# A change to a kernel

A Trainium2 kernel in raw Bass. Each change is traced through the code before it is run; then its result is given, and at the end why.

## The inputs

From the reference program:

~~~python
D_MODEL = 1024
BATCH = 1
SEQ = 256
DEPTH = 1
HEAD_DIM = 64
N_HEADS_FOX = 8
N_HEADS_DIL = 8
D_FOX = N_HEADS_FOX * HEAD_DIM
D_DIL = N_HEADS_DIL * HEAD_DIM
D_MIX = D_FOX + D_DIL
D_PROJ = 3 * D_FOX + 3 * D_DIL + N_HEADS_FOX
DIL_PATTERNS = ((128, 1), (512, 4), (2048, 16))
BLOCK = 128
ROPE_THETA = 10000.0
N_GROUPS = 4
EXPERTS_PER_GROUP = 8
N_EXPERTS = N_GROUPS * EXPERTS_PER_GROUP
TOP_K_INNER = 2
D_EXPERT = 512
EPS = 1e-6
NEG = -1e30
FORGET_BIAS_INIT = 3.0
DEPTH_2 = 2
GRID_W = 64
CTX_LEN = 256
N_DIFF_HEADS = 6
DIFF_HEAD_DIM = 64
DIFF_V_DIM = 2 * DIFF_HEAD_DIM
N_FOURIER_GROUPS = 4
FOURIER_GROUP_DIM = 64
ATTN_QK_W = N_DIFF_HEADS * 2 * DIFF_HEAD_DIM
ATTN_V_W = N_DIFF_HEADS * DIFF_V_DIM
FOURIER_W = N_FOURIER_GROUPS * FOURIER_GROUP_DIM
EVEN_IN_W = 2 * ATTN_QK_W + ATTN_V_W + FOURIER_W
EVEN_MIX_W = ATTN_V_W + FOURIER_W
CONV_K = 3
N_EXPERTS_2 = 16
EC_CAPACITY_FACTOR = 2
D_EXPERT_2 = 1024
ROPE_BASE = 10000.0
Q_BLOCK = 128
N_ODD = DEPTH_2 // 2
def setup_inputs(seed=0):
    out = dict(first_inputs(seed))
    for name, value in second_inputs(seed + 1).items():
        if name != "x":
            out[name + "_2"] = value
    return out
def setup_inputs(seed=0):
    import zlib
    import numpy as np
    out = dict(_drawn_inputs(seed))
    spreads = {}
    factors = {'q_norm_fox': 4.823,
     'k_norm_fox': 3.163,
     'q_norm_dil': 2.936,
     'k_norm_dil': 3.381,
     'out_norm_fox': 2.724,
     'out_norm_dil': 3.616,
     'b_router_group': 8.0,
     'b_router_expert': 4.656,
     'norm_mix_2': 5.848,
     'norm_ffn_2': 6.842,
     'attn_q_norm_2': 8.0,
     'attn_k_norm_2': 8.0,
     'lam_q1_2': 3.204,
     'lam_k1_2': 3.01,
     'lam_q2_2': 4.155,
     'lam_k2_2': 3.607,
     'attn_subln_2': 8.0}
    for name, (base, spread) in spreads.items():
        noise = np.random.default_rng([zlib.crc32(name.encode()), seed]).standard_normal(out[name].shape)
        drawn = base * np.exp(spread * noise) if base else spread * noise
        out[name] = __import__('jax').numpy.asarray(drawn.astype(out[name].dtype))
    for name, factor in factors.items():
        out[name] = (out[name] * factor).astype(out[name].dtype)
    return out
~~~

## The kernel

This version passes the check below. Parts that the changes do not touch are left out, as marked.

~~~python
from contextlib import ExitStack
import numpy as np
import concourse.bass as bass
from concourse import mybir
F32 = mybir.dt.float32
I32 = mybir.dt.int32
ALU = mybir.AluOpType
ACT = mybir.ActivationFunctionType
AX = mybir.AxisListType
P = 128
S = 256
T = S // P
D = 1024
KD = D // P
NC = 512
HD = 64
EPS = 1e-6
NEG = -1e30
SLOTS = 6
C = 32
E1, E2 = 32, 16
EP = 16
G1 = 4
# ... lines 24 to 30 left out
        self.first, self.done0, self.k0 = first, done0, k0
        self.scale, self.shift, self.gate = scale, shift, gate
# ... lines 33 to 84 left out
    items, at = [], {}
# ... lines 86 to 111 left out
def transformer_blocks(nc, x, ctx_in, w_in, w_out, w_gate, w_up, w_down, ada_w, ada_b, attn_w_in, attn_w_out,
                       conv_w_in, conv_w_out, moe_w_gate, moe_w_up, moe_w_down, router, const_in, cols_in, rows_in, out,
                       stop=None):
    items, ITEM = plan_items()
    stack = ExitStack()
    with stack:
        def sb(name, shape, dt=F32):
            return stack.enter_context(nc.sbuf_tensor(name, shape, dt))
        def sem(name):
            return stack.enter_context(nc.semaphore(name))
        bank = [stack.enter_context(nc.psum_tensor(f"bank{i}", [P, NC], F32)) for i in range(8)]
        ring = [sb(f"ring{i}", [P, KD, NC]) for i in range(SLOTS)]
# ... lines 124 to 128 left out
        xn = sb("xn", [P, T, D])
        hT = sb("hT", [P, KD, S])
        gate_rows = sb("gate_rows", [P, 2, 2, D])
        mod = sb("mod", [P, 2, 4, KD])
        mod_ctx = sb("mod_ctx", [P, 2, KD])
        condT = sb("condT", [P, KD, 32])
        zero_col = sb("zero_col", [P, 1])
        minus_half = sb("minus_half", [P, 8])
# ... lines 137 to 157 left out
        def col(name):
            return cols[:, COLS.index(name), :]
        ident = const("ident")
        arrived = [sem(f"arrived{i}") for i in range(SLOTS)]
# ... lines 162 to 168 stand in the diff
        def wait_item(pe, i):
            pe.wait_ge(arrived[i % SLOTS], 16 * (i // SLOTS + 1))
        x_loaded, const_loaded, ctx_loaded = sem("x_loaded"), sem("const_loaded"), sem("ctx_loaded")
        dve_chain, act_chain, pool_chain = sem("dve_chain"), sem("act_chain"), sem("pool_chain")
        chain_at = {"dve": 0, "act": 0, "pool": 0}
        def dve_step(ins):
            chain_at["dve"] += 1
            ins.then_inc(dve_chain, 1)
            nc.vector.wait_ge(dve_chain, chain_at["dve"])
        sums_ready, roots_done = sem("sums_ready"), sem("roots_done")
        chain_at["sums"] = chain_at["roots"] = 0
        def rooted(ins, sums, n):
            dve_step(ins)
            chain_at["sums"] += 1
            nc.vector.tensor_scalar(sums, sums, n * EPS, None, ALU.add).then_inc(sums_ready, 1)
            nc.vector.wait_ge(roots_done, chain_at["sums"])
        def root_pool(dst, src):
            chain_at["roots"] += 1
            nc.gpsimd.wait_ge(sums_ready, chain_at["roots"])
            nc.gpsimd.tensor_tensor(dst, src, minus_half[:, 0:src.shape[1]], ALU.pow).then_inc(roots_done, 1)
        def pool_step(ins):
# ... lines 190 to 261 stand in the diff
            if s == 0:
                pe.wait_ge(cond_done, 2)
                pe.wait_ge(fg_z, 1)
            elif s == 6:
                pe.wait_ge(fy_c, 1)
            else:
                pe.wait_ge(ada_used, s)
            for n in range(2):
# ... lines 270 to 275 left out
                last.then_inc(item_done, 1)
        def ada_rows_act(s):
            if s:
                nc.scalar.wait_ge(ada_sums, s)
            for n in range(2):
                nc.scalar.wait_ge(item_done, done_at[ITEM["ada", s] + n])
                nc.scalar.activation(ada_R[:, n * NC:(n + 1) * NC], AB[n][:, :], ACT.Copy).then_inc(ada_rows, 1)
# ... lines 283 to 292 left out
        def ada_use_dve(s):
# ... lines 294 to 306 left out
            for n, (dst, c) in enumerate(both):
                ins = nc.vector.tensor_tensor(dst, sums[:, c, :], col(f"b{l}{sec}"), ALU.add)
                if sec % 3 == 1:
                    dve_step(ins)
                    gain = col(f"norm_mix{l}" if sec < 3 else f"norm_ffn{l}")
                    ins = nc.vector.scalar_tensor_tensor(dst, dst, 1.0, gain, ALU.add, ALU.mult)
            ins.then_inc(ada_used, 1)
        def heads(name, units, sq, qn, tmp, first_ready):
# ... lines 315 to 343 left out
                    last = nc.tensor.matmul(bank[u % NB][:, 0:n], un["lhs"][:, k, :], ring[un["item"] % SLOTS][:, k, a:a + n],
                                            start=(k == 0), stop=(k == KD - 1))
# ... lines 346 to 363 left out
            def post_dve(u):
# ... lines 365 to 375 left out
                ins = nc.vector.tensor_tensor(view(qn[:, q % 2, 0:n]), view(bank[u % NB][:, 0:n]),
# ... lines 377 to 380 left out
                for m, gain in un["gains"]:
                    sl = slice(at * HD, (at + m) * HD)
                    ins = nc.vector.tensor_tensor(view(sq[:, q % 2, sl]), view(qn[:, q % 2, sl]),
# ... lines 384 to 386 left out
            def rope_pool(u):
# ... lines 388 to 398 left out
                src, dst = sq[:, q % 2, 0:n], qn[:, q % 2, 0:n]
# ... lines 400 to 402 left out
                for j in range(np_):
                    for a in range(2):
                        lo, so = (2 * j + a) * half, (2 * j + 1 - a) * half
                        ins = nc.gpsimd.tensor_tensor(view(tmp[:, 0:n])[:, :, lo:lo + half], view(src)[:, :, so:so + half],
# ... lines 407 to 410 left out
            def tr_heads_pe(u):
# ... lines 412 to 415 left out
                if un["rope"]:
                    pe.wait_ge(rot, nrot[u])
                    src = qn[:, q % 2, :]
                else:
                    pe.wait_ge(qgs, q + 1)
                    src = sq[:, q % 2, :]
# ... lines 422 to 426 left out
            def put_act(u):
# ... lines 428 to 431 left out
                nc.scalar.wait_ge(trs, q + 1)
                for a, m, dst in un["put"]:
                    ins = nc.scalar.activation(dst, TR[q % 2][:, a * P:(a + m) * P].rearrange("p (m q) -> p m q", q=P), ACT.Copy)
# ... lines 435 to 467 stand in the diff
        kT = [carve(4, S) for _ in range(2)]
        vv = [carve(T, NC) for _ in range(2)]
        bias1 = carve(8, S)
        bias0 = hT[:, 0:4, :].rearrange("p a b -> p (a b)").rearrange("p (h k) -> p h k", k=P)
        temps_at = arena_at[0]
        sq1, qn1, tmp1 = carve(2, NC), carve(2, NC), carve(NC)
# ... lines 474 to 479 left out
        units1 = []
        for c, name in enumerate(CHUNKS1):
            for t in range(T):
                un = dict(item=ITEM["proj1", c], lhs=hT[:, :, t * P:(t + 1) * P], cols=(0, NC))
                br = 0 if name[1] == "a" else 1
                if name[0] == "v":
                    un.update(kind="v", put=[((0, NC), vv[br][:, t, :])])
                else:
                    dst = (qT if name[0] == "q" else kT)[br]
# ... lines 489 to 495 stand in the diff
            for s_, v in hT_ready(0):
                nc.tensor.wait_ge(s_, v)
            for k in range(KD):
                last = nc.tensor.matmul(FG, router_sb[:, k, 68:76], hT[:, k, :], start=(k == 0), stop=(k == KD - 1))
            last.then_inc(fg_mm, 1)
# ... lines 501 to 504 left out
        def forget_act():
            nc.scalar.wait_ge(fg_z, 1)
            nc.scalar.activation(fa[0:8, :], fa[0:8, :], ACT.Exp, scale=-1.0).then_inc(act_chain, 1)
            nc.scalar.wait_ge(act_chain, 1)
            nc.scalar.activation(fa[0:8, :], fa[0:8, :], ACT.Ln, bias=const("ones")[0:8, 0:1]).then_inc(fg_ln, 1)
        def forget_sum_dve():
# ... lines 511 to 516 left out
            nc.vector.tensor_tensor_scan(fn[0:8, :], fa[0:8, :], fz[0:8, :], 0.0, ALU.mult, ALU.add).then_inc(fg_c, 1)
# ... lines 518 to 532 left out
        def bias_dve():
            for n, (b, t, h0, nh) in enumerate(BIAS):
                nc.vector.wait_ge(cb_mm, n + 1)
                w = P * (t + 1)
                dst = (bias1 if t else bias0)[:, h0:h0 + nh, :]
# ... lines 538 to 540 left out
        at_o, at_q, at_n = sem("at_out"), sem("at_outsq"), sem("at_normed")
# ... lines 542 to 607 left out
        def out1_act(g):
# ... lines 609 to 612 left out
            nc.scalar.activation(sq_junk[:, :], xn[:, t, br * NC:(br + 1) * NC], ACT.Square,
                                 accum_out=small[:, 104 + g:105 + g]).then_inc(at_q, 1)
        def out1_norm_dve(g):
            dve = nc.vector
            t, br, _ = att1[8 * g]
            sl = xn[:, t, br * NC:(br + 1) * NC]
# ... lines 619 to 621 left out
            nc.vector.tensor_scalar(sl, sl, r, float(NC) ** 0.5, ALU.mult, ALU.mult).then_inc(at_n, 1)
        def out1_pool(g):
            root_pool(small[:, 108 + g:109 + g], small[:, 104 + g:105 + g])
        LAST1 = len(att1) - 1
        def steps1():
# ... lines 627 to 634 left out
            for u in range(LAST1 + 4):
                if u <= LAST1:
# ... lines 637 to 642 stand in the diff
                        yield "out", (u - 3) // 8
                if u % 5 == 2 and s < 6:
                    yield "ada_mm", s
                if u % 5 == 4 and s < 6:
                    yield "ada_sum", s
                    s += 1
# ... lines 649 to 659 stand in the diff
                    ada_sum_pe(i)
                elif what == "tr":
                    h1["tr_pe"](i)
                elif what == "bias":
                    bias_pe()
                elif what == "scores":
                    scores_pe(i)
                elif what == "turn":
# ... lines 668 to 679 stand in the diff
                    h1["post_act"](i)
                elif what == "ada_mm":
                    ada_rows_act(i)
                elif what == "tr":
                    h1["put_act"](i)
                elif what == "scores":
# ... lines 686 to 695 stand in the diff
                    h1["post_dve"](i)
                    if i == 1:
# ... lines 698 to 704 left out
                elif what == "turn":
                    copy_dve(i)
# ... lines 707 to 713 stand in the diff
            for u in range(len(units1)):
                h1["rope_pool"](u)
# ... lines 716 to 727 left out
        rankm, comb = carve(T, E1), carve(T, E1)
        r_temps = [carve(T, E1) for _ in range(6)]
        logits = carve(T, G1 + E1)
# ... lines 731 to 741 stand in the diff
            last.then_inc(lg_mm, 1)
        def bc(a, *shape):
# ... lines 744 to 755 left out
        def route1_dve():
# ... lines 757 to 762 left out
            v.tensor_tensor(zg, logits[:, :, 0:G1], bc(gmax.unsqueeze(2), T, G1), ALU.subtract).then_inc(rt_dve, 1)
# ... lines 764 to 796 left out
            nc.tensor.matmul(R[:, 0:E1], const("before"), one_a[:, 0, :], start=True, stop=True)
            nc.tensor.matmul(R[:, E1:2 * E1], const("ones"), one_a[:, 0, :], start=True, stop=False)
            nc.tensor.matmul(R[:, E1:2 * E1], const("before"), one_a[:, 1, :], start=False, stop=True)
# ... lines 800 to 941 left out
        def expert_down_pe(M, k, e, r):
# ... lines 943 to 948 left out
            if M.nd == 1:
                w = wait_moe_item(pe, M, place_down(M, e, 0), r, k)[:, :, :].rearrange("p a b -> p (a b)").rearrange("p (k n) -> p k n", n=D)
# ... lines 951 to 963 left out
        def expert_back_pe(M, k, e, r):
            pe = nc.tensor
# ... lines 966 to 974 stand in the diff
                                     start=True, stop=True).then_inc(M.y, 1)
        def copy_up(M, k, e, hf, r, up):
            eng = nc.scalar if up == 0 or M.gate is not None else nc.vector
# ... lines 978 to 981 left out
            dst = (up_s if up else gate_s)[:, q % 2, :]
            if up == 0 or M.gate is not None:
                nc.scalar.activation(dst, bank[up][:, :], ACT.Copy).then_inc(M.u_copied if up else M.g_copied, 1)
            else:
                nc.vector.tensor_copy(dst, bank[up][:, :]).then_inc(M.u_copied, 1)
        def copy_wT_act(M, k, e, r):
# ... lines 988 to 990 left out
            nc.scalar.activation(wselT[:, e % 2, :], bank[7][:, 0:S], ACT.Copy).then_inc(M.wT, 1)
# ... lines 992 to 1005 left out
        def copy_z(M, k, e, n, r):
# ... lines 1007 to 1010 left out
            dst, src = z_s[:, n * NC:(n + 1) * NC], bank[3 + n][:, :]
            if M.gate is not None:
                nc.vector.tensor_tensor(dst, src, M.gate[:, n * NC:(n + 1) * NC], ALU.mult).then_inc(M.z1 if n else M.z0, 1)
            elif n == 0:
                nc.scalar.activation(dst, src, ACT.Copy).then_inc(M.z0, 1)
# ... lines 1016 to 1024 stand in the diff
        def expert_pe(M, k, e, r):
            expert_up_pe(M, k, e, r)
# ... lines 1027 to 1073 left out
        def all_experts(eng, step, M, k, between=None):
            step(M, k, 0, 0)
            step(M, k, 1, 0)
            if between:
                between()
            with eng.Fori(0, EP // 2 - 1) as r:
                step(M, k, 2, r)
                step(M, k, 3, r)
# ... lines 1082 to 1107 left out
        def load_expert(M, k, e, r, src, free):
            def put(i, rows_):
                free(M, k, i, r)
                slot = (M.first + i) % SLOTS
                nc.sync.dma_start(ring[slot][:, :, :].rearrange("p a b -> p (a b)").rearrange("p (k n) -> p k n", n=rows_.shape[2]),
                                  rows_).then_inc(M.arrived[slot], 16)
            if e < EP:
                x = (r * 2) + e
                for hf in range(M.nf):
                    for up in range(2):
                        put(place_up(M, e, hf, up), src(up, x, hf))
            if e:
                x = (r * 2) + (e - 1)
                for n in range(M.nd):
                    put(place_down(M, e - 1, n), src(2, x, n))
        def pass_sp(M, k, src, free):
            all_experts(nc.sync, lambda M, k, e, r: load_expert(M, k, e, r, src, free), M, k)
            load_expert(M, k, EP, 0, src, free)
        def free_in_pass(M, k, i, r):
            nc.sync.wait_ge(M.done, nth(M.done0 + i + 1 - SLOTS, M.per, r, k - M.k0))
        def src1(half):
            def src(what, x, n):
                if what == 2:
# ... lines 1131 to 1133 left out
        def src2(l):
            def src(what, x, n):
# ... lines 1136 to 1139 left out
        M1 = Mixture(kind1, 1, 1, *main, ITEM["moe", 0], done_at[ITEM["moe", 0]] - 1, 0, col("norm_ffn"), None, None)
        MX = Mixture(kind1, 1, 1, [sem(f"more_arrived{i}") for i in range(SLOTS)], sem("more_item_done"), 0, 0, 2, col("norm_ffn"), None, None)
        shifted = sem("slots_shifted")
# ... lines 1143 to 1162 left out
        M2 = [Mixture(kind2, 2, 2, *main, ITEM["moe", 1 + l], done_at[ITEM["moe", 1 + l]] - 1, l, mod[:, l, 3, :], mod[:, l, 2, :],
# ... lines 1164 to 1166 left out
        DV = 2 * HD
# ... lines 1168 to 1173 left out
        ctxT = carve(KD, S)
        temps2_at = arena_at[0]
        sq2, qn2, tmp2 = carve(2, NC), carve(2, NC), carve(NC)
# ... lines 1177 to 1185 left out
        units2 = []
        for n in range(5):
            for t in range(T):
# ... lines 1189 to 1191 left out
                elif n == 1:
                    un.update(gains=[(4, q_row), (4, k_row)],
                              put=[(0, 2, block(qT2[:, 4:6, :], t)), (2, 2, block(kT2[:, 0:2, :], t))])
# ... lines 1195 to 1200 left out
            for t in range(T):
# ... lines 1202 to 1208 left out
                else:
                    w = (NC, AW - NC)[n - 3]
                    un.update(kind="v", cols=(0, w), put=[((0, w), v2[:, T + t, (n - 3) * NC:(n - 3) * NC + w])])
# ... lines 1212 to 1218 stand in the diff
            pe = nc.tensor
            i = ITEM["proj2"] + 4
# ... lines 1221 to 1224 left out
            last.then_inc(item_done, 1)
# ... lines 1226 to 1256 left out
        a2_t, a2_c, a2_v, a2_o, a2_q, a2_n = (sem("a2_" + n) for n in ("turned", "copied", "values", "out", "outsq", "normed"))
# ... lines 1258 to 1270 left out
            dve_step(v.tensor_scalar(cols[0:AW // KD, COLS.index("subln"), :], cols[0:AW // KD, COLS.index("subln"), :],
                                     (1.0 - LAM_INIT) * float(DV) ** 0.5, None, ALU.mult))
# ... lines 1273 to 1308 left out
        def first2_act(u):
# ... lines 1310 to 1313 left out
            nc.scalar.activation(mixw[:, u % 2, :], pr2[:, 2 * (u % 2), :], ACT.Copy,
                                 scale=r2[:, 2 * (u % 2):2 * (u % 2) + 1]).then_inc(a2_p, 1)
# ... lines 1316 to 1345 left out
        def out2_dve(t):
# ... lines 1347 to 1349 left out
            for n, (h0, nh) in enumerate(((0, 4), (4, 2))):
                dst = xn[:, t, h0 * DV:(h0 + nh) * DV]
# ... lines 1352 to 1356 left out
            v.tensor_tensor(o, o, r6.unsqueeze(2).broadcast_to([P, NH2, DV]), ALU.mult).then_inc(a2_o, 1)
        L2 = len(att2) - 1
        def steps2():
# ... lines 1360 to 1367 left out
            for u in range(L2 + 4):
                if u <= L2:
                    yield "scores", u
                if 1 <= u <= L2 + 1:
# ... lines 1372 to 1377 stand in the diff
                        yield "out", (u - 3) // NH2
                if u % 2 == 0 and s < 12:
                    yield "ada_mm", s
                if u % 2 == 1 and s < 12:
# ... lines 1382 to 1392 stand in the diff
                elif what == "fourier":
                    fourier_pe()
                elif what == "scores":
# ... lines 1396 to 1398 left out
                elif what == "values":
                    values2_pe(i)
                elif what == "ada_mm":
# ... lines 1402 to 1418 stand in the diff
                elif what == "fourier":
                    fourier_act()
                elif what == "scores":
                    exp2_act(i)
                elif what == "mix":
                    first2_act(i)
                elif what == "turn":
# ... lines 1426 to 1441 stand in the diff
                    recip2_dve(i)
                elif what == "mix":
                    mix2_dve(i)
                elif what == "out":
# ... lines 1446 to 1452 stand in the diff
            norm_pool(3)
            for what, i in steps2():
                if what == "proj":
# ... lines 1456 to 1462 left out
        mix3 = carve(KD, S)
        c_copied, z_done, cv_done, mix_done = sem("c_copied"), sem("z_done"), sem("conv_done"), sem("mix_done")
        def odd_banks(i):
# ... lines 1466 to 1472 stand in the diff
                it = ITEM["proj3"] + i
                wait_item(pe, it)
                if i >= 3:
# ... lines 1476 to 1479 left out
                    else:
                        pe.wait_ge(mix_done, 4)
                for b in range(4):
                    for k in range(KD):
                        last = nc.tensor.matmul(odd_banks(i)[b // 2][:, (b % 2) * S:(b % 2 + 1) * S],
# ... lines 1485 to 1494 stand in the diff
                if n:
                    nc.scalar.wait_ge(z_done, 4)
                for b in range(2):
                    last = nc.scalar.activation(cg[:, 2 * b:2 * b + 2, :], odd_banks(i)[b][:, :].rearrange("p (a s) -> p a s", a=2), ACT.Copy)
                last.then_inc(c_copied, 1)
# ... lines 1500 to 1506 stand in the diff
                i = 3 * n
                v.wait_ge(item_done, done_at[ITEM["proj3"] + i + 1])
                v.wait_ge(c_copied, n + 1)
# ... lines 1510 to 1513 left out
                for j in range(3):
                    for b in range(4):
# ... lines 1516 to 1519 left out
                        else:
                            ins = v.scalar_tensor_tensor(conv[:, c, :], zp[:, c, j:j + S], w, conv[:, c, :], ALU.mult, ALU.add)
                        ins.then_inc(cv_done, 1)
                    v.wait_ge(cv_done, 12 * n + 4 * (j + 1))
                v.wait_ge(item_done, done_at[ITEM["proj3"] + i + 2])
                for b in range(4):
                    c = 4 * n + b
                    v.tensor_tensor(mix3[:, c, :], conv[:, c, :], odd_banks(i + 2)[b // 2][:, (b % 2) * S:(b % 2 + 1) * S],
                                    ALU.mult).then_inc(mix_done, 1)
# ... lines 1529 to 1532 left out
        def _(sp):
# ... lines 1534 to 1540 left out
            def load(a, b):
                for i in range(a, b):
# ... lines 1543 to 1545 left out
                    src, c = (ada_w[what[1]], what[2]) if what[0] == "ada" else (big[what[0]], what[1])
# ... lines 1547 to 1584 left out
        def _(act):
            act.wait_ge(setup_done, 1)
            act.wait_ge(const_loaded, 16 * 4)
            for c, name in enumerate(("c", "c_ctx")):
                nc.scalar.activation(condT[:, :, c], col(name), ACT.Silu).then_inc(cond_done, 1)
            for l in range(2):
# ... lines 1591 to 1610 stand in the diff
        def _(dve):
            dve.wait_ge(setup_done, 1)
            dve.wait_ge(const_loaded, 16 * 4)
# ... lines 1614 to 1652 stand in the diff
        "conv_w_in_2", "conv_w_out_2", "moe_w_gate_2", "moe_w_up_2", "moe_w_down_2"]
def layout(inputs):
# ... lines 1655 to 1679 left out
def kernel(**inputs):
# ... lines 1681 to 1685 left out
    args = [nc.dram_tensor(f"in_{n}", a.shape, mybir.dt.from_np(a.dtype), kind="ExternalInput").ap() for n, a in arrays.items()]
# ... lines 1687 to 1690 left out
~~~

## The check

Each version is built for the chip and then run in the instruction-level simulator with its race detector on. The run must end, and the outputs must be finite and agree with the reference within bounds. A version can fail by a data race, a semaphore race, a deadlock, NaN or inf, wrong values, a read of memory that it has not written, or a refusal by the build. The simulator fills memory that was never written with NaN and refuses most reads of bytes that still belong to an earlier tile.

## Change 1, to the kernel above

~~~diff
--- before.py
+++ after.py
@@ -162,7 +162,7 @@
         item_done = sem("item_done")
         done_at, released, n_done = {}, {}, 0
         for i in range(len(items)):
-            if not (items[i][0] in ("w_in", "attn_w_in") and i != ITEM["proj2"] + 4):
+            if items[i][0] not in ("w_in", "attn_w_in", "w_out", "attn_w_out", "conv_w_out") or i == ITEM["proj2"] + 4:
                 n_done += 1
                 done_at[i] = n_done
                 released[i] = (item_done, n_done)
@@ -190,72 +190,72 @@
             chain_at["pool"] += 1
             ins.then_inc(pool_chain, 1)
             nc.gpsimd.wait_ge(pool_chain, chain_at["pool"])
-        sq_done, norm_sums, norm_roots = sem("sq_done"), sem("norm_sums"), sem("norm_roots")
-        xn_done = sem("xn_done")
+        sq_done, norm_roots, xn_done = ([sem(f"{n}{t}") for t in range(T)] for n in ("sq_done", "norm_roots", "xn_done"))
         tr_done, hT_act, hT_dve = sem("tr_done"), sem("hT_act"), sem("hT_dve")
         ss = small[:, 0:2]
         rs = small[:, 2:4]
         TR = [bank[6], bank[7]]
+        AB = [bank[4], bank[5]]
         def norm_act(j, src, i, ready):
             act = nc.scalar
             for s, v in ready:
                 act.wait_ge(s, v)
             if i:
-                act.wait_ge(tr_done, 4 * i)
-            nc.scalar.activation(xn[:, 0, :], src[:, 0, :], ACT.Square, accum_out=ss[:, 0:1]).then_inc(sq_done, 1)
-            act.wait_ge(norm_roots, j + 1)
-            nc.scalar.activation(xn[:, 0, :], src[:, 0, :], ACT.Copy, scale=rs[:, 0:1]).then_inc(xn_done, 1)
+                act.wait_ge(tr_done, 4 * i - 2)
+            nc.scalar.activation(xn[:, 0, :], src[:, 0, :], ACT.Square, accum_out=ss[:, 0:1]).then_inc(sq_done[0], 1)
+            act.wait_ge(norm_roots[0], j + 1)
+            nc.scalar.activation(xn[:, 0, :], src[:, 0, :], ACT.Copy, scale=rs[:, 0:1]).then_inc(xn_done[0], 1)
         def norm_dve(j, src, i, ready):
             dve = nc.vector
             for s, v in ready:
                 dve.wait_ge(s, v)
             if i:
                 dve.wait_ge(tr_done, 4 * i)
-            dve_step(nc.vector.tensor_tensor_reduce(out=xn[:, 1, :], in0=src[:, 1, :], in1=src[:, 1, :], scale=1.0, scalar=0.0,
-                                                    op0=ALU.mult, op1=ALU.add, accum_out=ss[:, 1:2]))
-            dve.wait_ge(sq_done, j + 1)
-            nc.vector.tensor_scalar(ss, ss, 1.0 / D, EPS, ALU.mult, ALU.add).then_inc(norm_sums, 1)
-            dve.wait_ge(norm_roots, j + 1)
-            nc.vector.tensor_scalar(xn[:, 1, :], src[:, 1, :], rs[:, 1:2], None, ALU.mult).then_inc(xn_done, 1)
+            nc.vector.tensor_tensor_reduce(out=xn[:, 1, :], in0=src[:, 1, :], in1=src[:, 1, :], scale=1.0, scalar=0.0,
+                                           op0=ALU.mult, op1=ALU.add, accum_out=ss[:, 1:2]).then_inc(sq_done[1], 1)
+            dve.wait_ge(norm_roots[1], j + 1)
+            nc.vector.tensor_scalar(xn[:, 1, :], src[:, 1, :], rs[:, 1:2], None, ALU.mult).then_inc(xn_done[1], 1)
         def norm_pool(j):
-            nc.gpsimd.wait_ge(norm_sums, j + 1)
-            nc.gpsimd.tensor_tensor(rs, ss, minus_half[:, 0:T], ALU.pow).then_inc(norm_roots, 1)
-        def tr_pe(i, ready):
+            for t in range(T):
+                nc.gpsimd.wait_ge(sq_done[t], j + 1)
+                pool_step(nc.gpsimd.tensor_scalar(ss[:, t:t + 1], ss[:, t:t + 1], 1.0 / D, EPS, ALU.mult, ALU.add))
+                nc.gpsimd.tensor_tensor(rs[:, t:t + 1], ss[:, t:t + 1], minus_half[:, 0:1], ALU.pow).then_inc(norm_roots[t], 1)
+        def xn_ready(j, t):
+            return [(xn_done[t], j + 1)]
+        def tr_pe(i, t, ready, banks=TR):
             pe = nc.tensor
             for s, v in ready:
                 pe.wait_ge(s, v)
-            for kp in range(4):
-                n = 2 * i + kp // 2
-                if n:
-                    pe.wait_ge(hT_dve if kp % 2 else hT_act, n)
-                for kk in range(2):
-                    for t in range(T):
-                        last = nc.tensor.transpose(TR[kp % 2][:, kk * S + t * P:kk * S + (t + 1) * P],
-                                                   xn[:, t, 2 * kp + kk::KD], ident)
+            for b in range(2):
+                if 2 * i + t:
+                    pe.wait_ge((hT_act, hT_dve)[b], 2 * i + t)
+                for kk in range(4):
+                    last = nc.tensor.transpose(banks[b][:, kk * P:(kk + 1) * P], xn[:, t, 4 * b + kk::KD], ident)
                 last.then_inc(tr_done, 1)
-        def tr_act(i, dst, scale, shift):
-            for kp in (0, 2):
-                nc.scalar.wait_ge(tr_done, 4 * i + kp + 1)
-                for kk in range(2):
-                    k = 2 * kp + kk
-                    bias = zero_col[:, 0:1] if shift is None else shift[:, k:k + 1]
-                    last = nc.scalar.activation(dst[:, k, :], TR[0][:, kk * S:(kk + 1) * S], ACT.Identity, bias=bias,
-                                                scale=scale[:, k:k + 1])
-                last.then_inc(hT_act, 1)
-        def tr_dve(i, dst, scale, shift):
-            for kp in (1, 3):
-                nc.vector.wait_ge(tr_done, 4 * i + kp + 1)
-                for kk in range(2):
-                    k = 2 * kp + kk
-                    bias = zero_col[:, 0:1] if shift is None else shift[:, k:k + 1]
-                    last = nc.vector.tensor_scalar(dst[:, k, :], TR[1][:, kk * S:(kk + 1) * S], scale[:, k:k + 1], bias,
-                                                   ALU.mult, ALU.add)
-                last.then_inc(hT_dve, 1)
-        def hT_ready(i):
-            return [(hT_act, 2 * (i + 1)), (hT_dve, 2 * (i + 1))]
+        def tr_act(i, t, dst, scale, shift, banks=TR):
+            nc.scalar.wait_ge(tr_done, 4 * i + 2 * t + 1)
+            for k in range(4):
+                bias = zero_col[:, 0:1] if shift is None else shift[:, k:k + 1]
+                last = nc.scalar.activation(dst[:, k, t * P:(t + 1) * P], banks[0][:, k * P:(k + 1) * P], ACT.Identity, bias=bias,
+                                            scale=scale[:, k:k + 1])
+            last.then_inc(hT_act, 1)
+        def tr_dve(i, t, dst, scale, shift, banks=TR):
+            nc.vector.wait_ge(tr_done, 4 * i + 2 * t + 2)
+            for k in range(4, KD):
+                bias = zero_col[:, 0:1] if shift is None else shift[:, k:k + 1]
+                last = nc.vector.tensor_scalar(dst[:, k, t * P:(t + 1) * P], banks[1][:, (k - 4) * P:(k - 3) * P], scale[:, k:k + 1], bias,
+                                               ALU.mult, ALU.add)
+            last.then_inc(hT_dve, 1)
+        def both_act(i, *args):
+            for t in range(T):
+                tr_act(i, t, *args)
+        def both_dve(i, *args):
+            for t in range(T):
+                tr_dve(i, t, *args)
+        def hT_ready(i, t=T - 1):
+            return [(hT_act, 2 * i + t + 1), (hT_dve, 2 * i + t + 1)]
         setup_done, cond_done, gate_loaded = sem("setup_done"), sem("cond_done"), sem("gate_loaded")
         ada_rows, ada_sums, ada_used = sem("ada_rows"), sem("ada_sums"), sem("ada_used")
-        AB = [bank[4], bank[5]]
         ada_R = hT[:, 4:8, :].rearrange("p a b -> p (a b)")
         def ada_mm_pe(s):
             pe = nc.tensor
@@ -435,33 +435,37 @@
                 ins.then_inc(put_, 1)
             return dict(proj_pe=proj_pe, post_act=post_act, post_dve=post_dve, rope_pool=rope_pool, tr_pe=tr_heads_pe,
                         put_act=put_act, done=[(put_, len(qk)), (vput, len(vs))], put=put_)
-        out_added = sem("out_added")
+        out_mm, out_added = sem("out_mm"), sem("out_added")
         out_scaled = arena[:, ARENA - NC:ARENA]
-        def out_pe(o, lhs, ready):
+        for o in range(3):
+            for n in range(2):
+                released[ITEM["out", o] + n] = (out_mm, 4 * o + 2 + n + 1)
+        def out_pe(o, t, lhs, ready):
             pe = nc.tensor
             for s, v in ready:
                 pe.wait_ge(s, v)
             for n in range(2):
                 i = ITEM["out", o] + n
                 wait_item(pe, i)
-                for t in range(T):
-                    for k in range(KD):
-                        last = nc.tensor.matmul(bank[2 * n + t][:, :], lhs[:, k, t * P:(t + 1) * P], ring[i % SLOTS][:, k, :],
-                                                start=(k == 0), stop=(k == KD - 1))
-                last.then_inc(item_done, 1)
+                for k in range(KD):
+                    last = nc.tensor.matmul(bank[2 * t + n][:, :], lhs[:, k, t * P:(t + 1) * P], ring[i % SLOTS][:, k, :],
+                                            start=(k == 0), stop=(k == KD - 1))
+                last.then_inc(out_mm, 1)
         def out_dve(o, gate):
             dve = nc.vector
-            for n in range(2):
-                dve.wait_ge(item_done, done_at[ITEM["out", o] + n])
-                sl = slice(n * NC, (n + 1) * NC)
-                for t in range(T):
-                    src = bank[2 * n + t][:, :]
+            for t in range(T):
+                for n in range(2):
+                    dve.wait_ge(out_mm, 4 * o + 2 * t + n + 1)
+                    sl = slice(n * NC, (n + 1) * NC)
+                    src = bank[2 * t + n][:, :]
                     if gate is not None:
                         dve_step(nc.vector.tensor_tensor(out_scaled[:, :], src, gate[:, sl], ALU.mult))
                         src = out_scaled[:, :]
                     ins = nc.vector.tensor_tensor(h[:, t, sl], h[:, t, sl], src, ALU.add)
                     ins.then_inc(out_added, 1)
-                    dve.wait_ge(out_added, 4 * o + 2 * n + t + 1)
+                    dve.wait_ge(out_added, 4 * o + 2 * t + n + 1)
+        def out_ready(o, t):
+            return [(out_added, 4 * o + 2 * t + 2)]
         arena_at[0] = 0
         sq_junk = carve(NC)
         qT = [carve(4, S) for _ in range(2)]
@@ -489,7 +493,8 @@
                     un.update(kind="qk", gains=[(8, row(name[0] + ("_fox" if br == 0 else "_dil")))],
                               rope=rope_of(rope1, t) if br else None, put=[(0, 4, dst[:, :, t * P:(t + 1) * P])])
                 units1.append(un)
-        h1 = heads("h1", units1, sq1, qn1, tmp1, hT_ready(0))
+        units1[1]["ready"] = hT_ready(0)
+        h1 = heads("h1", units1, sq1, qn1, tmp1, hT_ready(0, 0))
         fg_mm, fg_z, fg_ln, fg_c = sem("fg_mm"), sem("fg_z"), sem("fg_ln"), sem("fg_c")
         FG = bank[5][0:8, 0:S]
         def forget_pe():
@@ -637,6 +642,8 @@
                     yield "scores", u
                 if 2 <= u <= LAST1 + 2:
                     yield "turn", u - 2
+                if u == LAST1 + 3:
+                    yield "first", 0
                 if u >= 3:
                     yield "values", u - 3
                     if (u - 3) % 8 == 7:
@@ -649,11 +656,15 @@
         def block1_pe():
             pe = nc.tensor
             pe.wait_ge(const_loaded, 16 * 4)
-            tr_pe(0, [(xn_done, 2)])
-            forget_pe()
+            tr_pe(0, 0, xn_ready(0, 0))
             for what, i in steps1():
                 if what == "proj":
+                    if i == 1:
+                        tr_pe(0, 1, xn_ready(0, 1))
+                        forget_pe()
                     h1["proj_pe"](i)
+                elif what == "first":
+                    tr_pe(1, 0, [(at_n, 2), (ada_used, 6)], AB)
                 elif what == "ada_mm":
                     ada_mm_pe(i)
                 elif what == "ada_sum":
@@ -668,12 +679,13 @@
                     turn_pe(i)
                 elif what == "values":
                     values_pe(i)
-            tr_pe(1, [(at_n, 4)])
-            out_pe(0, hT, hT_ready(1))
+            out_pe(0, 0, hT, hT_ready(1, 0))
+            tr_pe(1, 1, [(at_n, 4)], AB)
+            out_pe(0, 1, hT, hT_ready(1))
         def block1_act():
             act = nc.scalar
             norm_act(0, h, 0, [(x_loaded, 16)])
-            tr_act(0, hT, col("norm_mix"), None)
+            both_act(0, hT, col("norm_mix"), None)
             forget_act()
             for what, i in steps1():
                 if what == "proj":
@@ -686,10 +698,12 @@
                     exp_act(i)
                 elif what == "out":
                     out1_act(i)
-            tr_act(1, hT, col("out_norm"), None)
+                elif what == "first":
+                    tr_act(1, 0, hT, col("out_norm"), None, AB)
+            tr_act(1, 1, hT, col("out_norm"), None, AB)
         def block1_dve():
             norm_dve(0, h, 0, [(x_loaded, 16)])
-            tr_dve(0, hT, col("norm_mix"), None)
+            both_dve(0, hT, col("norm_mix"), None)
             forget_dve()
             for what, i in steps1():
                 if what == "proj":
@@ -707,7 +721,9 @@
                 elif what == "out":
                     out1_dve(i)
                     out1_norm_dve(i)
-            tr_dve(1, hT, col("out_norm"), None)
+                elif what == "first":
+                    tr_dve(1, 0, hT, col("out_norm"), None, AB)
+            tr_dve(1, 1, hT, col("out_norm"), None, AB)
             out_dve(0, None)
         def block1_pool():
             norm_pool(0)
@@ -731,11 +747,12 @@
         lg_mm, rt_act, rt_dve, rk_mm = sem("logits_mm"), sem("route_act"), sem("route_dve"), sem("rank_mm")
         rk_done, flag_done = sem("rank_done"), sem("flag_done")
         route_n = {"act": 0, "dve": 0, "pe": 0}
-        def logits_pe(m, i, c0, n):
-            pe = nc.tensor
-            for s_, v in hT_ready(i):
-                pe.wait_ge(s_, v)
-            for t in range(T):
+        def logits_pe(j, i, c0, n):
+            pe = nc.tensor
+            for t in range(T):
+                tr_pe(i, t, xn_ready(j, t))
+                for s_, v in hT_ready(i, t):
+                    pe.wait_ge(s_, v)
                 for k in range(KD):
                     last = nc.tensor.matmul(bank[0][:, t * n:(t + 1) * n], hT[:, k, t * P:(t + 1) * P], router_sb[:, k, c0:c0 + n],
                                             start=(k == 0), stop=(k == KD - 1))
@@ -966,9 +983,9 @@
             pe.wait_ge(M.z0, nth(e + 1, 1, r, k))
             pe.wait_ge(M.z1, nth(e + 1, 1, r, k))
             pe.wait_ge(M.wT, nth(e + 1, 1, r, k))
-            for n in range(2):
-                for t in range(T):
-                    i = 4 * e + 2 * n + t
+            for t in range(T):
+                for n in range(2):
+                    i = 4 * e + 2 * t + n
                     if i >= 2:
                         pe.wait_ge(M.y_added, nth(i - 1, 4, r, k))
                     nc.tensor.matmul(YB[i % 2][:, :], wselT[:, e % 2, t * P:(t + 1) * P], z_s[:, n * NC:(n + 1) * NC],
@@ -1016,9 +1033,9 @@
             else:
                 nc.vector.tensor_copy(dst, src).then_inc(M.z1, 1)
         def add_y_dve(M, k, e, r):
-            for n in range(2):
-                for t in range(T):
-                    i = 4 * e + 2 * n + t
+            for t in range(T):
+                for n in range(2):
+                    i = 4 * e + 2 * t + n
                     nc.vector.wait_ge(M.y, nth(i + 1, 4, r, k))
                     dst = h[:, t, n * NC:(n + 1) * NC]
                     nc.vector.tensor_tensor(dst, dst, YB[i % 2][:, :], ALU.add).then_inc(M.y_added, 1)
@@ -1212,7 +1229,8 @@
                 units2.append(un)
         FIRST_CTX = next(u for u, un in enumerate(units2) if un["rope"] is None and un["kind"] == "qk")
         units2[FIRST_CTX]["ready"] = hT_ready(4)
-        h2 = heads("h2", units2, sq2, qn2, tmp2, hT_ready(3))
+        units2[1]["ready"] = hT_ready(3)
+        h2 = heads("h2", units2, sq2, qn2, tmp2, hT_ready(3, 0))
         NU2 = len(units2)
         ft_c, fa_mm, fa_c, fy_mm, fy_c = sem("ft_c"), sem("fa_mm"), sem("fa_c"), sem("fy_mm"), sem("fy_c")
         def fourier_pe():
@@ -1372,6 +1390,8 @@
                     yield "mix", u - 1
                 if 2 <= u <= L2 + 2:
                     yield "turn", u - 2
+                if u == L2 + 3:
+                    yield "first", 0
                 if u >= 3:
                     yield "values", u - 3
                     if (u - 3) % NH2 == NH2 - 1:
@@ -1382,11 +1402,14 @@
                     yield "ada_sum", s
                     s += 1
         def block2_pe():
-            tr_pe(3, [(xn_done, 6)])
+            tr_pe(3, 0, xn_ready(2, 0))
             for what, i in steps2():
                 if what == "proj":
                     if i == FIRST_CTX:
-                        tr_pe(4, [(xn_done, 8), (h2["put"], FIRST_CTX - 2)])
+                        for t in range(T):
+                            tr_pe(4, t, xn_ready(3, t) + [(h2["put"], FIRST_CTX - 2)])
+                    if i == 1:
+                        tr_pe(3, 1, xn_ready(2, 1))
                     h2["proj_pe"](i)
                 elif what == "tr":
                     h2["tr_pe"](i)
@@ -1402,17 +1425,20 @@
                     ada_mm_pe(i)
                 elif what == "ada_sum":
                     ada_sum_pe(i)
-            tr_pe(5, [(a2_o, 2)])
-            out_pe(1, hT, hT_ready(5))
+                elif what == "first":
+                    tr_pe(5, 0, [(a2_o, 1), (ada_used, 12)], AB)
+            out_pe(1, 0, hT, hT_ready(5, 0))
+            tr_pe(5, 1, [(a2_o, 2)], AB)
+            out_pe(1, 1, hT, hT_ready(5))
         def block2_act(ready):
             norm_act(2, h, 3, ready)
-            tr_act(3, hT, mod[:, 0, 1, :], mod[:, 0, 0, :])
+            both_act(3, hT, mod[:, 0, 1, :], mod[:, 0, 0, :])
             norm_act(3, ctx_rows, 4, [(ctx_loaded, 16)])
             lambda_act()
             for what, i in steps2():
                 if what == "proj":
                     if i == FIRST_CTX:
-                        tr_act(4, ctxT, mod_ctx[:, 1, :], mod_ctx[:, 0, :])
+                        both_act(4, ctxT, mod_ctx[:, 1, :], mod_ctx[:, 0, :])
                     h2["post_act"](i)
                 elif what == "tr":
                     h2["put_act"](i)
@@ -1426,16 +1452,18 @@
                     copy2_act(i)
                 elif what == "ada_mm":
                     ada_rows_act(i)
-            tr_act(5, hT, col("subln"), None)
+                elif what == "first":
+                    tr_act(5, 0, hT, col("subln"), None, AB)
+            tr_act(5, 1, hT, col("subln"), None, AB)
         def block2_dve(ready):
             norm_dve(2, h, 3, ready)
-            tr_dve(3, hT, mod[:, 0, 1, :], mod[:, 0, 0, :])
+            both_dve(3, hT, mod[:, 0, 1, :], mod[:, 0, 0, :])
             norm_dve(3, ctx_rows, 4, [(ctx_loaded, 16)])
             lambda_dve()
             for what, i in steps2():
                 if what == "proj":
                     if i == FIRST_CTX:
-                        tr_dve(4, ctxT, mod_ctx[:, 1, :], mod_ctx[:, 0, :])
+                        both_dve(4, ctxT, mod_ctx[:, 1, :], mod_ctx[:, 0, :])
                     h2["post_dve"](i)
                 elif what == "scores":
                     max2_dve(i)
@@ -1446,7 +1474,9 @@
                     out2_dve(i)
                 elif what == "ada_sum":
                     ada_use_dve(i)
-            tr_dve(5, hT, col("subln"), None)
+                elif what == "first":
+                    tr_dve(5, 0, hT, col("subln"), None, AB)
+            tr_dve(5, 1, hT, col("subln"), None, AB)
             out_dve(1, gate_rows[:, 0, 0, :])
         def block2_pool():
             norm_pool(2)
@@ -1466,7 +1496,8 @@
             return [bank[2 * (i % 3)], bank[2 * (i % 3) + 1]]
         def odd_pe():
             pe = nc.tensor
-            tr_pe(7, [(xn_done, 12)])
+            for t in range(T):
+                tr_pe(7, t, xn_ready(5, t))
             for s_, v in hT_ready(7):
                 pe.wait_ge(s_, v)
             for i in range(6):
@@ -1485,10 +1516,11 @@
                                                 ring[it % SLOTS][:, k, b * P:(b + 1) * P], hT[:, k, :],
                                                 start=(k == 0), stop=(k == KD - 1))
                 last.then_inc(item_done, 1)
-            out_pe(2, mix3, [(mix_done, 8)])
+            for t in range(T):
+                out_pe(2, t, mix3, [(mix_done, 8)])
         def odd_act(ready):
             norm_act(5, h, 7, ready)
-            tr_act(7, hT, mod[:, 1, 1, :], mod[:, 1, 0, :])
+            both_act(7, hT, mod[:, 1, 1, :], mod[:, 1, 0, :])
             for n in range(2):
                 i = 3 * n
                 nc.scalar.wait_ge(item_done, done_at[ITEM["proj3"] + i])
@@ -1500,7 +1532,7 @@
         def odd_dve(ready):
             v = nc.vector
             norm_dve(5, h, 7, ready)
-            tr_dve(7, hT, mod[:, 1, 1, :], mod[:, 1, 0, :])
+            both_dve(7, hT, mod[:, 1, 1, :], mod[:, 1, 0, :])
             dve_step(v.memset(zp[:, :, 0:1], 0.0))
             dve_step(v.memset(zp[:, :, S + 1:S + 2], 0.0))
             for n in range(2):
@@ -1591,20 +1623,20 @@
                 for n, sec in enumerate((G_M, G_F)):
                     act.dma_start(gate_rows[:, l, n, :], ada_b[l:l + 1, sec * D:(sec + 1) * D].broadcast_to([P, D])).then_inc(gate_loaded, 16)
             block1_act()
-            norm_act(1, h, 2, [(out_added, 4)])
-            tr_act(2, hT, col("norm_ffn"), None)
+            norm_act(1, h, 2, out_ready(0, 0))
+            both_act(2, hT, col("norm_ffn"), None)
             route1_act()
             for k in range(2):
                 pass_act(M1, k)
             more_passes(act, lambda p, k, half: pass_act(MX, k), at_end=True)
-            block2_act([(M1.y_added, 8 * EP)])
-            norm_act(4, h, 6, [(out_added, 8)])
-            tr_act(6, hT, mod[:, 0, 3, :], mod[:, 0, 2, :])
+            block2_act([(M1.y_added, 8 * EP - 2)])
+            norm_act(4, h, 6, out_ready(1, 0))
+            both_act(6, hT, mod[:, 0, 3, :], mod[:, 0, 2, :])
             route2_act(0)
             pass_act(M2[0], 0)
-            odd_act([(M2[0].y_added, 4 * EP)])
-            norm_act(6, h, 8, [(out_added, 12)])
-            tr_act(8, hT, mod[:, 1, 3, :], mod[:, 1, 2, :])
+            odd_act([(M2[0].y_added, 4 * EP - 2)])
+            norm_act(6, h, 8, out_ready(2, 0))
+            both_act(8, hT, mod[:, 1, 3, :], mod[:, 1, 2, :])
             route2_act(1)
             pass_act(M2[1], 1)
         @block.vector
@@ -1614,39 +1646,36 @@
             for name in ("k_fox", "k_dil", "k_att"):
                 dve_step(nc.vector.tensor_scalar(row(name), row(name), float(HD) ** 0.5, None, ALU.mult))
             block1_dve()
-            norm_dve(1, h, 2, [(out_added, 4)])
-            tr_dve(2, hT, col("norm_ffn"), None)
+            norm_dve(1, h, 2, out_ready(0, 1))
+            both_dve(2, hT, col("norm_ffn"), None)
             route1_dve()
             for k in range(2):
                 pass_dve(M1, k, k)
             more_passes(dve, more_dve, at_end=True)
             block2_dve([(M1.y_added, 8 * EP)])
-            norm_dve(4, h, 6, [(out_added, 8)])
-            tr_dve(6, hT, mod[:, 0, 3, :], mod[:, 0, 2, :])
+            norm_dve(4, h, 6, out_ready(1, 1))
+            both_dve(6, hT, mod[:, 0, 3, :], mod[:, 0, 2, :])
             route2_dve(0)
             pass_dve(M2[0], 0, 0)
             odd_dve([(M2[0].y_added, 4 * EP)])
-            norm_dve(6, h, 8, [(out_added, 12)])
-            tr_dve(8, hT, mod[:, 1, 3, :], mod[:, 1, 2, :])
+            norm_dve(6, h, 8, out_ready(2, 1))
+            both_dve(8, hT, mod[:, 1, 3, :], mod[:, 1, 2, :])
             route2_dve(1)
             pass_dve(M2[1], 1, 0)
         @block.tensor
         def _(pe):
             block1_pe()
-            tr_pe(2, [(xn_done, 4)])
-            logits_pe(0, 2, 0, G1 + E1)
+            logits_pe(1, 2, 0, G1 + E1)
             rank_pe()
             for k in range(2):
                 pass_pe(M1, k)
             more_passes(pe, lambda p, k, half: pass_pe(MX, k))
             block2_pe()
-            tr_pe(6, [(xn_done, 10)])
-            logits_pe(1, 6, G1 + E1, E2)
+            logits_pe(4, 6, G1 + E1, E2)
             route2_pe(0)
             pass_pe(M2[0], 0)
             odd_pe()
-            tr_pe(8, [(xn_done, 14)])
-            logits_pe(2, 8, G1 + E1 + E2, E2)
+            logits_pe(6, 8, G1 + E1 + E2, E2)
             route2_pe(1)
             pass_pe(M2[1], 1)
 _BIG = ["x", "ctx_2", "w_in", "w_out", "w_gate", "w_up", "w_down", "ada_w_2", "ada_b_2", "attn_w_in_2", "attn_w_out_2",
~~~

### Trace

1. Hunks in order.
   - `done_at`: drops all out-projection items from `item_done`.
   - Norm: per-row-tile `sq_done`, `norm_roots`, `xn_done`. Pool now forms the mean, in `ss`.
   - `tr_pe/tr_act/tr_dve`: split by t, with a `banks` argument; `AB` = banks 4, 5.
   - `out_pe/out_dve`: t-major, banks `2*t+n`, new `out_mm`, `released` overwritten for six items.
   - Unit 1 of `units1`/`units2`: gets `ready`. `forget_pe` goes behind projection 0.
   - `steps1/steps2`: "first" step, transposes of t=0 in AB before the last values.
   - `logits_pe`: takes the transposes in.
   - Expert y order: t-major. ACT's norm waits shrink by 2.
   - Callers adjusted.

2. Norm. `sq_done[t]` is raised once per j by one engine (ACT for 0, DVE for 1). Pool waits `j + 1`, does mult/add through `pool_step`, then `ALU.pow` with `.then_inc(norm_roots[t], 1)`. All operands are SBUF columns. The next Square on ss[:,0] follows ACT's own wait on `norm_roots[0]`, after Pool's read. The formula 1/D, +EPS is unchanged.

3. Is xn[:,0] overwritten too early by `act.wait_ge(tr_done, 4 * i - 2)`? Per i, `tr_pe` gives four increments: two for t=0, two for t=1. For i=3, 10 = 8 + 2, which is `tr_pe(2,0)` finished. Expert reads of xn, if any, precede the last y matmuls. The wait `8 * EP - 2` = 126 covers the t=0 additions, because the order is now 4e+0, 4e+1 for t=0 in both `expert_back_pe` and `add_y_dve`. Closed.

4. Transposes. `tr_pe(0,0)` has no wait on `hT_act` or `hT_dve`. `tr_pe(0,1)` waits `hT_act` and `hT_dve` at 1, `tr_pe(1,0)` at 2, `tr_pe(8,1)` at 17. The consumers wait tr_done 4i+2t+1 and +2. Column k = 4b+kk maps to `dst[:, k, ...]`, the same stride KD as before. Each bank holds 4*128 = 512 floats, exactly full.

5. Does projection 0 before `tr_pe(0,1)` deadlock? It needs only hT counts of 1, which `tr_act(0,0)`/`tr_dve(0,0)` raise. ACT and DVE then wait for tr_done 3 and 4, which PE issues next. `forget_pe` waits the full `hT_ready(0)` before FG. For block 2, norm_dve(3) needs tr_done 16, from `tr_pe(3,1)` ahead of projection 1. No cycle shows.

6. "first" at u=34 in block 1: `at_n, 2` and `ada_used, 6`. The sixth ada sum is yielded at u=29, so AB and `ada_R` are released. In block 2 the last is yielded at u=11, and "first" comes at u=14. Which tiles groups 0 and 1 name, and which banks values use, stand in left-out lines. `out_pe(0, 0, ...)` writes banks 0, 1 without at_n 4; nothing printed puts the last values group there.

7. Out projection counts. The t=0 matmuls give out_mm 4o+n+1, t=1 gives 4o+2+n+1, and `out_dve` waits 4o+2t+n+1: right. `released[ITEM["out", o] + n] = (out_mm, 4 * o + 2 + n + 1)` names the last read of each slot. For loads that go through `released`, this closes. Question: do all loads that reuse those slots use it?

8. The expert loads printed do not. `load_expert` calls `free(M, k, i, r)`, and the printed function is `nc.sync.wait_ge(M.done, nth(M.done0 + i + 1 - SLOTS, M.per, r, k - M.k0))`. M1 and M2 have `done0 = done_at[ITEM["moe", ...]] - 1` and `*main`, apparently arrived/item_done. For i < 6 this counts backwards across the six ring items before the experts, and so assumes each raised `item_done` once.

9. Numbers for M1, taking the item order of use: 6 w_in items (3080 columns by 512, rest in the router), 12 ada items, 2 w_out, then moe at 20.
   - Before: ada 12 + out 2 gives done0 = 14. Expert item i=0 goes to slot 20%6 = 2, whose occupant is item 14 (ada index 8, done 9). The wait is 14+0+1-6 = 9. Exact.
   - Item i=4: slot 0, occupant item 18 (out 0), done 13, wait 13. Exact.
   - Item i=5: slot 1, occupant out 1, done 14, wait 14. Exact.

10. After: done0 = 12.
   - i=0 waits 7, but ada index 8 in that slot has done 9.
   - i=4 waits 11 and i=5 waits 12; these occupants are the two out items, which now raise only `out_mm` and have no count of their own in `item_done`.
   - With ada loads two per step, SP has already waited 7 and 8 for items 18 and 19 (prior occupants ada 6 and 7). The wait of 7 for i=0 then passes at once.
   - ada 8 belongs to s=4, whose matmuls are yielded at u=22, while ada 7 (s=3) was at u=17. The expert DMA therefore enters slot 2 before PE reads ada 8.

11. Could something else order it? The exact item order and SP's body (lines 1547 to 1584) are left out. The diff does not touch them, and `released` now names another semaphore only for the out items. Item i=5 is put inside `eng.Fori` at e=2 with a register r, so the affine count is what serves it, and it no longer covers out item 1. The same offset of two holds for both M2 mixtures: proj3's six items keep counting, the two conv_w_out items do not.

12. Consequence: a DMA write to `ring[slot]` unordered with PE's matmul reads of that slot. It also raises `arrived[slot]` past the value PE still waits for, so a semaphore race stands nearby. The Trainium skill's DMA page puts any semaphore wait of a DMA on the issuing sequencer before dispatch, so the DMA's place in SP's queue does not by itself order it behind PE's reads.

13. Remaining: `logits_pe(j, ...)` with j = 1, 4, 6 matches the norm indices. Bank 0 is written after `hT_ready(i, t)`, with all four out_added per o consumed through norm waits for t=0, 1. `odd_pe` is sound.

14. Weighing: norm, transpose and y reorderings close. The expert prefetch loses two counts per ring turn, and overwrites weights still to be read on every schedule if the unseen SP code uses `free_in_pass`. The forecast is a data race on the ring, met before wrong values; a semaphore race on `arrived` is the nearest alternative.

Verdict before the run: it fails with a data race (chance of passing: 14 in 100).

### Result

The version failed with a data race.

~~~text
RaceCondition: Single-core race (core 0)
WRITE(ring1) without proper synchronization with prior op READ(ring1) which is PE instruction #469, but this WRITE is only synchronized with PE instructions through #468. The current op is SDMA packets on HWDGE queue of SP (qSPDynamicHW) engines 0,1,2,3,4,5,6,7,8,9,10,11,12,13,14,15 (#30 on engine 0).
Prior Instruction I-5614 :  PE Matmult wait:S[arrived1]>=64 out=[dt.float32@bank3_set:[[512, 128], [1, 512]]] in=[dt.float32@ring1_set:[[4096, 128], [1, 512]], dt.float32@hT_set+128:[[2048, 128], [1, 128]]] start_tensor_calc=True stop_tensor_calc=False tile_size=(128, 128) tile_position=(0, 0) 
Current Instruction I-119 :  SP DMACopy out=[dt.float32@ring1_set:[[4096, 128], [1, 4096]], R64[SP_bcreg0_lo:SP_bcreg0_hi]] in=[dt.float32@in_w_gate_set:R[SP_tmp_117][[4096, 128], [1, 4096]], R64[SP_bcreg0_lo:SP_bcreg0_hi]] queue=qSPDynamicHW mode=Copy oob_is_err=True cce_op=AluOpType.bypass single_packet=False ant_dge_precooked=True  update:S[arrived1]+=16
~~~

## Trying a fix

Step 11 found it: the w_gate DMA into ring1 is likely the first `Fori` load, i=5, whose count no longer covers out item 1. That item is 19, read by PE #469 into bank3 after `S[arrived1]>=64`. Its last read must raise `item_done` again.

~~~diff
--- before.py
+++ after.py
@@ -163,5 +163,5 @@
         done_at, released, n_done = {}, {}, 0
         for i in range(len(items)):
-            if items[i][0] not in ("w_in", "attn_w_in", "w_out", "attn_w_out", "conv_w_out") or i == ITEM["proj2"] + 4:
+            if not (items[i][0] in ("w_in", "attn_w_in") and i != ITEM["proj2"] + 4):
                 n_done += 1
                 done_at[i] = n_done
@@ -438,7 +438,4 @@
         out_mm, out_added = sem("out_mm"), sem("out_added")
         out_scaled = arena[:, ARENA - NC:ARENA]
-        for o in range(3):
-            for n in range(2):
-                released[ITEM["out", o] + n] = (out_mm, 4 * o + 2 + n + 1)
         def out_pe(o, t, lhs, ready):
             pe = nc.tensor
@@ -451,10 +448,13 @@
                     last = nc.tensor.matmul(bank[2 * t + n][:, :], lhs[:, k, t * P:(t + 1) * P], ring[i % SLOTS][:, k, :],
                                             start=(k == 0), stop=(k == KD - 1))
-                last.then_inc(out_mm, 1)
+                last.then_inc(item_done if t else out_mm, 1)
         def out_dve(o, gate):
             dve = nc.vector
             for t in range(T):
                 for n in range(2):
-                    dve.wait_ge(out_mm, 4 * o + 2 * t + n + 1)
+                    if t:
+                        dve.wait_ge(item_done, done_at[ITEM["out", o] + n])
+                    else:
+                        dve.wait_ge(out_mm, 2 * o + n + 1)
                     sl = slice(n * NC, (n + 1) * NC)
                     src = bank[2 * t + n][:, :]
~~~

The t=1 matmuls are the last readers of both out items and raise `item_done` once each, so `done0` is 14 again and i=5 waits for 14. The same holds for the two `M2` mixtures. `out_mm` keeps only t=0, two counts per `o`, matching the new DVE waits. PE raises both in order. The row-tile order stays. What remains is a fault hidden later, such as the left-out waits of `copy_z` against the new y order. Chance of passing: 84 in 100.

The patched version failed with a data race.

~~~text
PsumBankConflict: PSUM bank conflict (core 0): PE WRITE(bank6) and the earlier DVE READ(bank6) both use PSUM bank 6, partitions 0-31, and nothing orders them: the earlier instruction is DVE instruction #493 and engine PE is only synchronized with DVE instructions through #491. Two engines may not access one 2048-byte PSUM bank within the same 32-partition quadrant at the same time, reads included and whether or not their bytes overlap (here partitions 0-127 on DVE and 0-127 on PE): the bank is one single-ported RAM per partition and the hardware does not arbitrate. On trn2 the NEFF runs to completion and NRT reports TRAINIUM_NC_ERROR_TYPE_PSUM_COLLISION (NRT_EXEC_COMPLETED_WITH_ERR, code 1004), a colliding read can return corrupted data and a colliding Activation or DVE write is mostly dropped; measured for every pairing of a PE write, an Activation read or write and a DVE read or write in one block, clean across quadrants and across banks. Order the two with a semaphore wait, or put them on different banks. (neuron-cc's scheduler fences such pairs, in a pass concourse does not run; 
~~~

### A second try, on top of the first

The ring race is gone; the run now shows another fault that it hid. PE writes bank6 while DVE #493 may still read it, and PE is ordered only behind DVE #491. The gap of two fits `block2_act([(M1.y_added, 8 * EP - 2)])`: ACT scales `xn[:, 0]` after addition 126, and `tr_pe(3, 0, xn_ready(2, 0))` needs only that result and the old hT counts. Additions 127 and 128 still read `YB[0]` and `YB[1]`; bank6 is likely `YB[1]`. The transposes write `TR[0]`, which is bank6. Before the change, `xn_done` at 6 included DVE's norm, behind all 128 additions. While both use bank6, the repair must order PE's first transpose after the last addition; a wait on PE keeps ACT's early norm. `odd_pe` has the same slip through `4 * EP - 2`.

~~~diff
--- before.py
+++ after.py
@@ -1403,5 +1403,5 @@
                     s += 1
         def block2_pe():
-            tr_pe(3, 0, xn_ready(2, 0))
+            tr_pe(3, 0, xn_ready(2, 0) + [(M1.y_added, 8 * EP)])
             for what, i in steps2():
                 if what == "proj":
@@ -1498,5 +1498,5 @@
             pe = nc.tensor
             for t in range(T):
-                tr_pe(7, t, xn_ready(5, t))
+                tr_pe(7, t, xn_ready(5, t) + [(M2[0].y_added, 4 * EP)])
             for s_, v in hT_ready(7):
                 pe.wait_ge(s_, v)
~~~

DVE raises `y_added` on each addition, so counts 128 and 64 follow the last reads of `YB`, and both transposes into bank6 and bank7 come after them. No cycle arises: PE has already issued every y matmul that those additions need. The out-projection handoffs read banks 0 to 3 while the next transposes write 6 and 7, so they lack this conflict. The risk lies in block 2, where the early `first` and `out_pe(1, 0)` depend on banks that left-out lines choose. Chance of passing: 77 in 100.

The patched version passed the check.

The passing run bears out both patches, though not on a chip. They cure the faults: the loop's count again includes the out items, and PE waits for the last additions. Given up is the overlap of PE's first transposes with additions 127 and 128. No run tested the `odd_pe` wait alone. The extra passes through `MX` are a mixture of their own, and the body of `more_passes` is left out, so nothing printed shows that the wait on `M1.y_added` covers their last additions. "Its last read must raise `item_done` again" is too strong: a wait on `out_mm` >= 4 before the loop would also serve. The bank of `YB[1]` was a guess at left-out lines. "The same holds for the two `M2` mixtures" is true of the formula only. An `M2` expert has six items, so the two static steps put items 0 to 9 and the loop begins at item 10, whose slot last held expert item 4. Its count was exact in change 1 too.

## Why change 1 failed

A lookup entry such as `released` orders only the loads that consult it and those issued after them; the loop's loads use a computed count. Before the change the two out items stood in that count. The rule comes from the code and the first message; the Trainium skill's DMA page agrees that a semaphore wait on the issuing sequencer orders a DMA. A chip could overwrite weights still to be read; that was not run.

The second fault has another rule: a wait narrowed to one row tile's data also drops the ordering it gave on shared banks. The Trainium skill's PSUM page asks for order by bank and quadrant, whatever the addresses. The old `xn_done` total counted DVE's share, which came after all additions; the per-tile `xn_done[0]` does not.

The trace in hindsight. Step 11 decided the first fault: item 5 sits in the `Fori`, and its affine count "no longer covers out item 1". The waits for item 5, 14 in step 9 and 12 in step 10, hold, though the item order was left out. Its offset for `M2` falls only on items put before the loop; which waits those puts use stands in left-out lines.

Step 10 is false: "The expert DMA therefore enters slot 2 before PE reads ada 8". The first message shows SP ordered through an out-projection matmul, past every ada read, and a race in slot 1. Steps 8 and 10 guessed that the static puts of items 0 to 4 use `free_in_pass`.

Step 14 is false in more than one place. "On every schedule" is too strong: a missing order lets the overwrite happen and does not force it. "Loses two counts per ring turn": the shortfall of two concerns only the items that follow the out items in the ring, and from item 6 the wait `done0 + i - 5` is exactly the count of expert item i - 6. "Norm, transpose and y reorderings close": the second run found PE's transposes unordered with the last y additions. Step 3 weighed the wait of 126 for the t=0 data and closed without asking which bank the two t=1 additions still read.

Step 13's "`odd_pe` is sound" fails by the same reasoning, since its norm waits for `4 * EP - 2`; no run stopped there. Step 12's semaphore race on `arrived`, which step 14 repeats, is false for this load. PE already waited for `arrived1` >= 64 in `out_pe(0, 0, ...)`, before #468, and SP is ordered through #468. The new increment therefore comes after the increments that PE's later wait for 64 counts, and such an increment is safe. Only the data in the slot was unprotected.

To carry over. When some items stop raising a shared counter, find every wait that computes its value arithmetically, especially inside a register loop, and recount its first trip against the slot's last occupant; updating the lookup table does not reach it. When a wait is narrowed to the data it needs, also list the buffers and banks that the wider wait protected.
